# A change to a kernel

A Trainium2 kernel in Tile. Each change is traced through the code before it is run; then its result is given, and at the end why.

## The reference

~~~python
import math
import jax, jax.numpy as jnp
from jax import lax
import numpy as np
D_MODEL = 1024
BATCH = 1
SEQ = 1024
DEPTH = 2
N_A_LAYERS = DEPTH // 2
N_B_LAYERS = DEPTH - N_A_LAYERS
RET_HEADS = 4
RET_QK_DIM = D_MODEL // RET_HEADS
RET_V_DIM = 2 * RET_QK_DIM
RET_CHUNK = 128
DIFF_HEAD_DIM = 64
DIFF_HEADS = D_MODEL // (2 * DIFF_HEAD_DIM)
Q_BLOCK = 128
D_FF = ((8 * D_MODEL // 3 + 127) // 128) * 128
CONV_WIDTH = 3
ROPE_BASE = 10000.0
EPS = 1e-6
kernel_name = "yoco_retention_diffattn_convffn"
def rms_norm(x, g=None):
    xf = x.astype(jnp.float32)
    y = xf * lax.rsqrt(jnp.mean(xf * xf, axis=-1, keepdims=True) + EPS)
    if g is not None:
        y = y * g.astype(jnp.float32)
    return y.astype(x.dtype)
def rotary(x, pos):
    half = x.shape[-1] // 2
    inv = 1.0 / (ROPE_BASE ** jnp.linspace(0.0, 1.0, half, dtype=jnp.float32))
    ang = pos.astype(jnp.float32)[:, None] * inv[None, :]
    cos = jnp.cos(ang)[None, :, None, :]
    sin = jnp.sin(ang)[None, :, None, :]
    xf = x.astype(jnp.float32)
    x1, x2 = xf[..., :half], xf[..., half:]
    return jnp.concatenate([x1 * cos - x2 * sin, x1 * sin + x2 * cos], axis=-1).astype(x.dtype)
def retention(xn, w_in, w_out):
    B, S, _ = xn.shape
    H, dk, dv, C = RET_HEADS, RET_QK_DIM, RET_V_DIM, RET_CHUNK
    dt = xn.dtype
    proj = xn @ w_in
    q, k, v, g = jnp.split(proj, [H * dk, 2 * H * dk, 2 * H * dk + H * dv], axis=-1)
    pos = jnp.arange(S)
    q = rotary(q.reshape(B, S, H, dk), pos)
    k = rotary(k.reshape(B, S, H, dk), pos) * (dk ** -0.5)
    v = v.reshape(B, S, H, dv)
    log_gamma = jnp.log1p(-jnp.power(2.0, -5.0 - jnp.arange(H, dtype=jnp.float32)))
    idx = jnp.arange(C, dtype=jnp.float32)
    rel = idx[:, None] - idx[None, :]
    decay_mask = jnp.where(rel[None] >= 0,
                           jnp.exp(log_gamma[:, None, None] * jnp.maximum(rel, 0.0)[None]),
                           0.0).astype(dt)
    q_decay = jnp.exp(log_gamma[None, :] * (idx[:, None] + 1.0)).astype(dt)
    k_decay = jnp.exp(log_gamma[None, :] * (C - 1.0 - idx[:, None])).astype(dt)
    chunk_decay = jnp.exp(log_gamma * C).astype(dt)
    n = S // C
    def to_chunks(t):
        return jnp.moveaxis(t.reshape(B, n, C, H, t.shape[-1]), 1, 0)
    def step(state, qkv):
        qc, kc, vc = qkv
        s = jnp.einsum('bihd,bjhd->bhij', qc, kc) * decay_mask[None]
        inner = jnp.einsum('bhij,bjhe->bihe', s, vc)
        cross = jnp.einsum('bihd,bhde->bihe', qc * q_decay[None, :, :, None], state)
        new_state = (state * chunk_decay[None, :, None, None]
                     + jnp.einsum('bjhd,bjhe->bhde', kc * k_decay[None, :, :, None], vc))
        return new_state, inner + cross
    state0 = jnp.zeros((B, H, dk, dv), dt)
    _, out = lax.scan(step, state0, (to_chunks(q), to_chunks(k), to_chunks(v)))
    out = jnp.moveaxis(out, 0, 1).reshape(B, S, H, dv)
    out = rms_norm(out).reshape(B, S, H * dv)
    return (jax.nn.silu(g) * out) @ w_out
def diff_attention(xn, k_sh, v_sh, w_q, lam_params, subln_g, w_out, lambda_init):
    B, S, _ = xn.shape
    H, d = DIFF_HEADS, DIFF_HEAD_DIM
    q = (xn @ w_q).reshape(B, S, H, 2, d) * (d ** -0.5)
    nb = S // Q_BLOCK
    q_blocks = jnp.moveaxis(q.reshape(B, nb, Q_BLOCK, H, 2, d), 1, 0)
    lp = lam_params.astype(jnp.float32)
    lam = jnp.exp(jnp.sum(lp[0] * lp[1])) - jnp.exp(jnp.sum(lp[2] * lp[3])) + lambda_init
    kpos = jnp.arange(S)
    def block(args):
        i, qb = args
        qpos = i * Q_BLOCK + jnp.arange(Q_BLOCK)
        s = jnp.einsum('bqhcd,bkhcd->bhcqk', qb, k_sh).astype(jnp.float32)
        s = jnp.where(kpos[None, :] <= qpos[:, None], s, -jnp.inf)
        p = jax.nn.softmax(s, axis=-1)
        a = p[:, :, 0] - lam * p[:, :, 1]
        return jnp.einsum('bhqk,bkhe->bqhe', a.astype(v_sh.dtype), v_sh)
    o = lax.map(block, (jnp.arange(nb), q_blocks))
    o = jnp.moveaxis(o, 0, 1).reshape(B, S, H, 2 * d)
    o = rms_norm(o, subln_g) * (1.0 - lambda_init)
    return o.reshape(B, S, H * 2 * d) @ w_out
def conv_ffn(xn, w_up, conv_w, conv_b, w_down):
    S = xn.shape[1]
    h = xn @ w_up
    hp = jnp.pad(h, ((0, 0), (CONV_WIDTH - 1, 0), (0, 0)))
    hc = conv_b
    for j in range(CONV_WIDTH):
        hc = hc + hp[:, j:j + S] * conv_w[j]
    g, u = jnp.split(hc, 2, axis=-1)
    return (jax.nn.silu(g) * u) @ w_down
def setup_inputs(seed: int = 0) -> dict:
    key = jax.random.key(seed)
    ks = jax.random.split(key, 24)
    D, F = D_MODEL, D_FF
    ret_in = 2 * RET_HEADS * RET_QK_DIM + 2 * RET_HEADS * RET_V_DIM
    ret_v = RET_HEADS * RET_V_DIM
    diff_w = DIFF_HEADS * 2 * DIFF_HEAD_DIM
    def w(k, shape, fan_in):
        return jax.random.normal(k, shape, jnp.float32) * (fan_in ** -0.5)
    def gain(k, shape):
        return 1.0 + 0.02 * jax.random.normal(k, shape, jnp.float32)
    return {
        "x": jax.random.normal(ks[0], (BATCH, SEQ, D), jnp.float32),
        "a_norm_pre": gain(ks[1], (N_A_LAYERS, D)),
        "a_norm_post": gain(ks[2], (N_A_LAYERS, D)),
        "a_w_in": w(ks[3], (N_A_LAYERS, D, ret_in), D),
        "a_w_out": w(ks[4], (N_A_LAYERS, ret_v, D), ret_v),
        "kv_norm": gain(ks[5], (D,)),
        "w_kv": w(ks[6], (D, 2 * diff_w), D),
        "b_norm_pre": gain(ks[7], (N_B_LAYERS, D)),
        "b_norm_post": gain(ks[8], (N_B_LAYERS, D)),
        "b_w_q": w(ks[9], (N_B_LAYERS, D, diff_w), D),
        "b_lambda": 0.1 * jax.random.normal(ks[10], (N_B_LAYERS, 4, DIFF_HEAD_DIM), jnp.float32),
        "b_subln": gain(ks[11], (N_B_LAYERS, 2 * DIFF_HEAD_DIM)),
        "b_w_out": w(ks[12], (N_B_LAYERS, diff_w, D), diff_w),
        "ffn_norm_pre": gain(ks[13], (DEPTH, D)),
        "ffn_norm_post": gain(ks[14], (DEPTH, D)),
        "ffn_w_up": w(ks[15], (DEPTH, D, 2 * F), D),
        "ffn_conv_w": w(ks[16], (DEPTH, CONV_WIDTH, 2 * F), CONV_WIDTH),
        "ffn_conv_b": 0.02 * jax.random.normal(ks[17], (DEPTH, 2 * F), jnp.float32),
        "ffn_w_down": w(ks[18], (DEPTH, F, D), F),
    }
def reference(x, a_norm_pre, a_norm_post, a_w_in, a_w_out, kv_norm, w_kv,
              b_norm_pre, b_norm_post, b_w_q, b_lambda, b_subln, b_w_out,
              ffn_norm_pre, ffn_norm_post, ffn_w_up, ffn_conv_w, ffn_conv_b, ffn_w_down):
    B, S, _ = x.shape
    H, d = DIFF_HEADS, DIFF_HEAD_DIM
    k_sh = None
    v_sh = None
    for layer in range(DEPTH):
        if layer < N_A_LAYERS:
            i = layer
            h = retention(rms_norm(x, a_norm_pre[i]), a_w_in[i], a_w_out[i])
            x = x + rms_norm(h, a_norm_post[i])
        else:
            i = layer - N_A_LAYERS
            if i == 0:
                kv = rms_norm(x, kv_norm) @ w_kv
                k_flat, v_flat = jnp.split(kv, 2, axis=-1)
                k_sh = k_flat.reshape(B, S, H, 2, d)
                v_sh = v_flat.reshape(B, S, H, 2 * d)
            lambda_init = 0.8 - 0.6 * math.exp(-0.3 * layer)
            h = diff_attention(rms_norm(x, b_norm_pre[i]), k_sh, v_sh, b_w_q[i],
                               b_lambda[i], b_subln[i], b_w_out[i], lambda_init)
            x = x + rms_norm(h, b_norm_post[i])
        h = conv_ffn(rms_norm(x, ffn_norm_pre[layer]), ffn_w_up[layer],
                     ffn_conv_w[layer], ffn_conv_b[layer], ffn_w_down[layer])
        x = x + rms_norm(h, ffn_norm_post[layer])
    return x
_drawn_inputs = setup_inputs
def setup_inputs(seed=0):
    import zlib
    import numpy as np
    out = dict(_drawn_inputs(seed))
    spreads = {}
    factors = {'kv_norm': 3.107,
     'b_norm_pre': 4.824,
     'b_norm_post': 17.367,
     'b_subln': 13.553,
     'ffn_norm_post': 3.043}
    for name, (base, spread) in spreads.items():
        noise = np.random.default_rng([zlib.crc32(name.encode()), seed]).standard_normal(out[name].shape)
        drawn = base * np.exp(spread * noise) if base else spread * noise
        out[name] = __import__('jax').numpy.asarray(drawn.astype(out[name].dtype))
    for name, factor in factors.items():
        out[name] = (out[name] * factor).astype(out[name].dtype)
    return out
~~~

## The kernel

This version passes the check below. Parts that the changes do not touch are left out, as marked.

~~~python
import math
from contextlib import ExitStack
from functools import partial
import numpy as np
import concourse.bass as bass
import concourse.tile as tile
from concourse import mybir
from concourse.masks import make_identity
from concourse._compat import with_exitstack
F32 = mybir.dt.float32
F32R = mybir.dt.float32r
BF16 = mybir.dt.bfloat16
AF = mybir.ActivationFunctionType
ALU = mybir.AluOpType
AX = mybir.AxisListType
PSUM = bass.MemoryType.PSUM
DRAM = bass.MemoryType.DRAM
P = 128
S = 1024
D = 1024
NK = D // P
NS = S // P
RH = 4
DK = 256
DV = 512
CH = 512
NJ = CH // P
DH = 8
FF = 2816
NF = FF // P
NE = RH * DV // P
EPS = 1e-6
LAMBDA_INIT = 0.8 - 0.6 * math.exp(-0.3 * 1)
NEG = -1.0e30
N_BESIDE = 4
ORDERED = {mybir.EngineType.Pool, mybir.EngineType.Activation, mybir.EngineType.DVE}
def group_sizes(n):
    rest = n - 3
    return [1] * (rest % 2) + [2] * (rest // 2) + [3]
@with_exitstack
def trunk(ctx: ExitStack, tc: tile.TileContext, A, out, dbg=None):
    nc = tc.nc
    const = ctx.enter_context(tc.tile_pool(name="const", bufs=1))
    dram = ctx.enter_context(tc.tile_pool(name="dram", bufs=1, space=DRAM))
    rawp = ctx.enter_context(tc.tile_pool(name="rawp", bufs=2))
    small = ctx.enter_context(tc.tile_pool(name="small", bufs=4))
    xta = ExitStack()
    xtp = xta.enter_context(tc.tile_pool(name="xta", bufs=1))
    ident = const.tile([P, P], F32, name="ident")
    make_identity(nc, ident)
    mhalf = const.tile([P, 1], F32, name="mhalf")
    nc.vector.memset(mhalf, -0.5)
    gains4 = const.tile([P, 4, NK], F32, name="gains4")
# ... lines 54 to 58 left out
    def open_junk(pool, n):
        junk[0] = pool.tile([P, n], BF16, name="junk")
    def new_xt(pool):
        xh = [pool.tile([P, NK, 512], F32R, name=f"xh{c}", tag=f"xh{c}") for c in range(2)]
        xl = [pool.tile([P, NK, 512], F32R, name=f"xl{c}", tag=f"xl{c}") for c in range(2)]
        return xh, xl
    def load_raw(src):
        raw = rawp.tile([P, 1024], F32, name="raw")
        nc.sync.dma_start(out=raw, in_=src)
        return raw
    def split_to(hi, lo, src):
        nc.scalar.activation(out=hi, in_=src, func=AF.Copy)
        nc.vector.tensor_tensor(out=lo, in0=src, in1=hi.bitcast(F32), op=ALU.subtract)
    def load_w(pool, src, gain=None):
        raw = load_raw(src)
        if gain is not None:
            n = 1024 // gain.shape[1]
            v = raw.rearrange("p (k n) -> p k n", n=n)
            nc.gpsimd.tensor_tensor(out=v, in0=v, in1=gain.unsqueeze(2).broadcast_to([P, gain.shape[1], n]),
                                    op=ALU.mult)
        hl = pool.tile([P, 2, 1024], F32R, name="hl", tag="hl")
        split_to(hl[:, 0, :], hl[:, 1, :], raw)
        return hl
    def mm3(out, sh, sl, mh, ml, start, stop):
        nc.tensor.matmul(out, sh, mh, start=start, stop=False)
        nc.tensor.matmul(out, sh, ml, start=False, stop=False)
        nc.tensor.matmul(out, sl, mh, start=False, stop=stop)
    def rstd(ss, eps):
        r = small.tile([P, 1], F32, name="rstd")
        nc.gpsimd.tensor_scalar(out=r, in0=ss, scalar1=1.0, scalar2=eps, op0=ALU.mult, op1=ALU.add)
        nc.gpsimd.tensor_tensor(out=r, in0=r, in1=mhalf, op=ALU.pow)
        return r
    def mean_square(src, n, to=None):
        ss = small.tile([P, 1], F32, name="ss")
        nc.scalar.activation(out=junk[0][:, :src.shape[1]] if to is None else to, in_=src, func=AF.Square, scale=1.0 / math.sqrt(n), accum_out=ss)
        return ss
    def load_gain(pool, name, src):
        g = pool.tile([P, D], F32, name=name, tag=name)
        nc.sync.dma_start(out=g, in_=src.partition_broadcast(P))
        return g
    def transposed(psp, xn):
        ps = psp.tile([P, NK, P], F32, name="ps")
        for k in range(NK):
            nc.tensor.transpose(ps[:, k, :], xn[:, k * P:(k + 1) * P], ident)
        return ps
    def into_xt(ps, sb, xt):
        xh, xl = xt
        c, b = divmod(sb, 4)
        cols = slice(b * P, (b + 1) * P)
        split_to(xh[c][:, :, cols], xl[c][:, :, cols], ps)
    def finish(mm, add, pool, psp, gpost, x_old, x_new, xt, order=tuple(range(NS))):
        live = {}
        def load(sb):
            live["old", sb] = pool.tile([P, D], F32, name="xold", tag="w4")
            nc.sync.dma_start(out=live["old", sb], in_=x_old[sb])
        def at(t):
            return order[t] if 0 <= t < NS else None
        def power(key, sb):
            live[key, sb] = rstd(live.pop((key, sb)), EPS)
        def scale(sb):
            hs, t = live.pop(("hs", sb))
            nc.vector.scalar_tensor_tensor(out=t, in0=hs, scalar=live.pop(("r", sb)), in1=gpost,
                                           op0=ALU.mult, op1=ALU.mult)
            live["t", sb] = t
        def residual(sb, eng):
            t = live["t", sb]
            eng.tensor_tensor(out=t, in0=t, in1=live.pop(("old", sb)), op=ALU.add)
            if xt is None:
                nc.sync.dma_start(out=x_new[sb], in_=t)
        load(order[0])
        turned = None
        for t in range(NS + 3):
            if at(t + 1) is not None:
                load(at(t + 1))
            a, c = at(t - 1), at(t - 2) if xt is not None else None
            with tc.manual_schedule(engines=ORDERED):
                if turned is not None:
                    into_xt(*turned, xt)
                    turned = None
                if a is not None:
                    live["hs", a] = add(a, None)
                    live["r", a] = mean_square(live["hs", a][0], D)
                if c is not None:
                    live["q", c] = mean_square(live["t", c], D)
                    nc.scalar.dma_start(out=x_new[c], in_=live["t", c])
                if a is not None:
                    power("r", a)
                if c is not None:
                    power("q", c)
                if a is not None:
                    scale(a)
                if c is not None:
                    xh = live["xh", c] = pool.tile([P, D], F32, name="xhn", tag="w4")
                    nc.scalar.activation(out=xh, in_=live.pop(("t", c)), func=AF.Copy, scale=live.pop(("q", c)))
                if a is not None:
                    residual(a, nc.vector if t in (NS, NS - 1) and xt is None or t == NS else nc.gpsimd)
            if xt is None and t == NS - 1:
                break
            if t < NS:
# ... lines 158 to 160 left out
            d = at(t - 3)
            if xt is not None and d is not None:
                turned = transposed(psp, live.pop(("xh", d))), d
        if turned is not None:
            into_xt(*turned, xt)
        if xt is None:
# ... lines 167 to 171 left out
            r = small.tile([P, 1], F32, name="rstd")
# ... lines 173 to 182 left out
    def scratch(name):
        return [dram.tile([P, D], F32, name=f"{name}{sb}") for sb in range(NS)]
    def proj_t(ps, w, xt, halves=(0, 1)):
        xh, xl = xt
        for c in halves:
            for k in range(NK):
                ws = slice(k * P, (k + 1) * P)
                mm3(ps[:, c * 512:(c + 1) * 512], w[:, 0, ws], w[:, 1, ws], xh[c][:, k, :], xl[c][:, k, :],
                    k == 0, k == NK - 1)
    def proj_v(ps, wpair, xt, sb):
        xh, xl = xt
        c, b = divmod(sb, 4)
        xs = slice(b * P, (b + 1) * P)
        for k in range(NK):
            w = wpair[k // 4]
            ws = slice((k % 4) * 256, (k % 4 + 1) * 256)
            mm3(ps, xh[c][:, k, xs], xl[c][:, k, xs], w[:, 0, ws], w[:, 1, ws], k == 0, k == NK - 1)
# ... lines 200 to 202 left out
    o_ret = [dram.tile([4, P, NS, P], F32, name=f"oret{h}") for h in range(RH)]
    o_dif = scratch("odif")
    ps_pool = ExitStack()
    psp = ps_pool.enter_context(tc.tile_pool(name="ps", bufs=4, space=PSUM, reuse_waits="tile"))
    xt = new_xt(xtp)
    with ExitStack() as p1:
        hlp = p1.enter_context(tc.tile_pool(name="hlp1", bufs=3, reuse_waits="tile"))
        vpool = p1.enter_context(tc.tile_pool(name="vpool", bufs=1, reuse_waits="tile"))
        def v_tiles():
            return [[vpool.tile([P, NJ, DV], F32R, name=f"v{n}{c}") for c in range(2)] for n in "hl"]
        def v_weights(h, half):
            return [load_w(hlp, A["w_v"][2 * h + half, kh]) for kh in range(2)]
        def v_split(v, half, c, ps):
            cols = slice(half * 256, (half + 1) * 256)
            split_to(v[0][c][:, :, cols], v[1][c][:, :, cols], ps)
        def project_v(h, v, half):
            w = v_weights(h, half)
            for c in range(2):
                ps = psp.tile([P, NJ, 256], F32, name="ps")
                for j in range(NJ):
                    proj_v(ps[:, j, :], w, xt, c * NJ + j)
                v_split(v, half, c, ps)
        v0 = v_tiles()
        with tc.tile_pool(name="p0", bufs=3, side="right") as p0:
            open_junk(p0, D)
            xs = {}
            def load_x(sb):
                xs[sb] = p0.tile([P, D], F32, name="xn")
                nc.sync.dma_start(out=xs[sb], in_=x_in[sb])
            def first_norm(sb):
                xh = p0.tile([P, D], F32, name="xhn", bufs=2)
                xn = xs.pop(sb)
                r = rstd(mean_square(xn, D), EPS)
                nc.vector.scalar_tensor_tensor(out=xh, in0=xn, scalar=r, in1=gpre, op0=ALU.mult, op1=ALU.mult)
                into_xt(transposed(psp, xh), sb, xt)
# ... lines 238 to 243 left out
            for sb in range(NS):
# ... lines 245 to 249 left out
                if j == 0:
                    ps = psp.tile([P, NJ, 256], F32, name="ps")
# ... lines 252 to 254 left out
        tmp = p1.enter_context(tc.tile_pool(name="tmp1", bufs=5, reuse_waits="tile"))
        qkp = p1.enter_context(tc.tile_pool(name="qkp", bufs=1, reuse_waits="tile"))
        cos = qkp.tile([P, S], F32, name="cos")
        sin = qkp.tile([P, S], F32, name="sin")
        def rope(off, ps):
            hi = qkp.tile([P, 2, S], F32R, name=f"qk{off}h")
            lo = qkp.tile([P, 2, S], F32R, name=f"qk{off}l")
            for c in range(2):
                cs = slice(c * 512, (c + 1) * 512)
                for d, (f0, f1, op) in enumerate(((cos, sin, ALU.subtract), (sin, cos, ALU.add))):
                    a = tmp.tile([P, 512], F32, name="t2", tag="t2")
                    b = tmp.tile([P, 512], F32, name="t2", tag="t2")
# ... lines 267 to 271 left out
        def project_qk(h, off):
            ps = []
            for d in range(2):
                w = load_w(hlp, A["w_t"][off + 2 * h + d])
                if h == 0 and off == 0 and d == 1:
                    load_tables()
                ps.append(psp.tile([P, S], F32, name="ps"))
                proj_t(ps[d], w, xt)
            return rope(off, ps)
        rt = p1.enter_context(tc.tile_pool(name="rt", bufs=1, reuse_waits="tile"))
        tri = rt.tile([P, CH], BF16, name="tri")
        tabs = rt.tile([P, 3, NJ, RH], F32, name="tabs")
        identr = rt.tile([P, P], F32R, name="identr")
        def load_tables():
            nc.sync.dma_start(out=cos, in_=A["cos"])
            nc.sync.dma_start(out=sin, in_=A["sin"])
            traw = tmp.tile([P, CH], F32, name="t2", tag="t2")
            nc.sync.dma_start(out=traw, in_=A["tri"])
            nc.vector.tensor_copy(out=tri, in_=traw)
            nc.sync.dma_start(out=tabs, in_=A["tabs"])
            nc.vector.tensor_copy(out=identr, in_=ident)
        def scores(h, q, k, c):
            spots = ((0, 0, 0), (0, 512, 1), (1, 0, 2), (0, 896, 3))
            ps = [psp.tile([P, 1024], F32, name="ps") for _ in range(2)]
# ... lines 296 to 303 left out
            for t, o, j in spots:
                n = CH - j * P
                pt = rt.tile([P, 2, n], F32R, name=f"pt{j}")
                a = tmp.tile([P, 512], F32, name="t2", tag="t2")
# ... lines 308 to 313 left out
        def k_natural(h, k):
            kn = []
            for d in range(2):
                ps = psp.tile([P, NJ, P], F32, name="ps")
# ... lines 318 to 321 left out
                t = rt.tile([P, 2, NJ, P], F32R, name=f"kn{d}")
                for j in range(NJ):
                    sc = tabs[:, 1, j, h:h + 1]
                    nc.scalar.activation(out=t[:, 0, j, :], in_=ps[:, j, :], func=AF.Copy, scale=sc)
                    nc.vector.scalar_tensor_tensor(out=t[:, 1, j, :], in0=ps[:, j, :], scalar=sc,
                                                   in1=t[:, 0, j, :].bitcast(F32),
# ... lines 328 to 330 left out
        def make_state(kn, vh, vl):
            st = rt.tile([P, 2, 2, DV], F32R, name="state")
            ps = psp.tile([P, 2, DV], F32, name="ps")
            for d in range(2):
                for j in range(NJ):
                    mm3(ps[:, d, :], kn[d][:, 0, j, :], kn[d][:, 1, j, :], vh[0][:, j, :], vl[0][:, j, :],
                        j == 0, j == NJ - 1)
            split_to(st[:, 0], st[:, 1], ps)
            return st
        def outputs(h, c, pt, vh, vl, q, st):
            for pair in range(2):
                ps = psp.tile([P, 2, DV], F32, name="ps")
                for u in range(2):
                    i = 2 * pair + u
                    for j in range(i + 1):
                        isl = slice((i - j) * P, (i - j + 1) * P)
                        mm3(ps[:, u, :], pt[j][:, 0, isl], pt[j][:, 1, isl], vh[c][:, j, :], vl[c][:, j, :],
                            j == 0, st is None and j == i)
                    if st is not None:
                        qs = slice(c * CH + i * P, c * CH + (i + 1) * P)
                        for d in range(2):
                            mm3(ps[:, u, :], q[0][:, d, qs], q[1][:, d, qs], st[:, 0, d, :], st[:, 1, d, :],
                                False, d == 1)
                for u in range(2):
                    i = 2 * pair + u
                    o = tmp.tile([P, DV], F32, name="t2", tag="t2")
                    r = rstd(mean_square(ps[:, u, :], DV, o), tabs[:, 2, i, h:h + 1])
                    nc.scalar.activation(out=o, in_=ps[:, u, :], func=AF.Copy, scale=r)
                    nc.scalar.dma_start(out=o_ret[h][:, :, c * NJ + i, :].rearrange("e p n -> p e n"),
                                      in_=o.rearrange("p (e n) -> p e n", n=P))
# ... lines 361 to 372 left out
    def gated(wk, up, n_blk, w_down, fin):
        acc = [None] * NS
        def products(ps, acts, ws, sb, fs, whole=True):
            ss = slice(sb * P, (sb + 1) * P)
            for halves in ((0, 1),) if whole else ((0,), (1,)):
                for f in fs:
                    ah, al = acts[f][:, 0, ss], acts[f][:, 1, ss]
                    for a, m, n in ((ah, 0, 0), (ah, 1, 1), (al, 0, 2)):
                        for half in halves:
                            hs = slice(half * 512, (half + 1) * 512)
                            nc.tensor.matmul(ps[:, half, :], a, ws[f][:, m, hs], start=f == 0 and n == 0,
                                             stop=f == len(ws) - 1 and n == 2)
        def new_ps():
            return psp.tile([P, 2, 512], F32, name="ps")
        def flat(ps):
            return ps.rearrange("p a b -> p (a b)")
        def down(first, acts, ids):
            ws = [load_w(wk.hlp, w_down[i]) for i in ids]
            for sb in range(NS):
                ps = new_ps()
                products(ps, acts, ws, sb, range(len(ws)))
                if first:
                    acc[sb] = wk.accp.tile([P, D], F32, name="acc")
                    nc.vector.tensor_copy(out=acc[sb], in_=flat(ps))
                else:
                    nc.vector.tensor_tensor(out=acc[sb], in0=flat(ps), in1=acc[sb], op=ALU.add)
# ... lines 399 to 401 left out
        for gi, g in enumerate(sizes):
# ... lines 403 to 405 left out
            for u, i in enumerate(ids):
                acts.append(up(i))
                if u == 0 and todo is not None:
                    down(*todo)
            todo = (gi == 0, acts, ids)
# ... lines 411 to 413 left out
        EARLY = 2
# ... lines 415 to 431 left out
        def add(sb, half):
            ps, a = flat(sums[sb]), acc[sb]
            if half is not None:
                hs = slice(half * 512, (half + 1) * 512)
                ps, a = ps[:, hs], a[:, hs]
            nc.vector.tensor_tensor(out=a, in0=ps, in1=a, op=ALU.add)
            return a, a
# ... lines 439 to 441 left out
    def open_mid(wk, tag, side):
        st = wk.mid = ExitStack()
        wk.accp = st.enter_context(tc.tile_pool(name="acc" + tag, bufs=8, side=side, reuse_waits="tile"))
        wk.w4 = st.enter_context(tc.tile_pool(name="w4" + tag, bufs=6, side=side, reuse_waits="tile"))
        wk.gp = st.enter_context(tc.tile_pool(name="gp" + tag, bufs=1, side=side, reuse_waits="tile"))
        open_junk(wk.gp, D)
    def open_ops(wk, tag):
        st = wk.ops = ExitStack()
        wk.hlp = st.enter_context(tc.tile_pool(name="hlp" + tag, bufs=5, reuse_waits="tile"))
        wk.actp = st.enter_context(tc.tile_pool(name="act" + tag, bufs=3, reuse_waits="tile"))
    def ret_up(wk, xt):
        def up(e):
            w = load_w(wk.hlp, A["w_t"][16 + e])
            on = wk.w4.tile([P, NS, P], F32, name="on", tag="w4")
            nc.sync.dma_start(out=on, in_=o_ret[e // 4][e % 4])
            ps = psp.tile([P, S], F32, name="ps")
            proj_t(ps, w, xt)
            pso = psp.tile([P, S], F32, name="ps")
            for sb in range(NS):
                nc.tensor.transpose(pso[:, sb * P:(sb + 1) * P], on[:, sb, :], ident)
            sg = wk.w4.tile([P, S], F32, name="sg", tag="w4")
            nc.scalar.activation(out=sg, in_=ps, func=AF.Silu)
            nc.vector.tensor_tensor(out=sg, in0=pso, in1=sg, op=ALU.mult)
            act = wk.actp.tile([P, 2, S], F32R, name="act")
# ... lines 466 to 468 left out
    def ffn_up(wk, layer, xt, tail, w_pool=None, on_drained=None):
        cw = []
        gpre = gains4[:, 2 + layer, :]
        def conv(n, ps, hc, c0, c1):
            if not cw:
                cw.append(wk.gp.tile([P, 2 * NF, 4], F32, name="cw"))
                nc.sync.dma_start(out=cw[0], in_=A["conv"][layer])
            nc.scalar.activation(out=hc[:, c0:c1], in_=ps[:, c0:c1], func=AF.Identity, scale=cw[0][:, n, 2:3],
                                 bias=cw[0][:, n, 3:4])
            for j in (1, 2):
                b = max(c0, j)
                nc.vector.scalar_tensor_tensor(out=hc[:, b:c1], in0=ps[:, b - j:c1 - j],
                                               scalar=cw[0][:, n, 2 - j:3 - j],
                                               in1=hc[:, b:c1], op0=ALU.mult, op1=ALU.add)
        def gate(hg, hu, act, c0, c1, eng):
            cs = slice(c0, c1)
            nc.scalar.activation(out=hg[:, cs], in_=hg[:, cs], func=AF.Silu)
            eng.tensor_tensor(out=hg[:, cs], in0=hg[:, cs], in1=hu[:, cs], op=ALU.mult)
            split_to(act[:, 0, cs], act[:, 1, cs], hg[:, cs])
        def tiles():
            return [wk.w4.tile([P, S], F32, name="hc", tag="w4") for _ in range(2)]
        def up(f):
# ... lines 491 to 494 left out
            if f == 0:
                ws = [load_w(w_pool or wk.hlp, A["w_up"][layer, n], gpre) for n in ns]
                for w in ws:
                    next(tail)
                    pss.append(psp.tile([P, S], F32, name="ps"))
# ... lines 500 to 502 left out
                for ps, w in zip(pss, ws):
                    proj_t(ps, w, xt, (1,))
                if on_drained is not None:
                    on_drained()
            hc = tiles()
            for u, n in enumerate(ns):
                if f > 0:
                    w = load_w(wk.hlp, A["w_up"][layer, n], gpre)
                    pss.append(psp.tile([P, S], F32, name="ps"))
                    proj_t(pss[u], w, xt)
                conv(n, pss[u], hc[u], 0, S)
            act = wk.actp.tile([P, 2, S], F32R, name="act")
            gate(*hc, act, 0, S, nc.gpsimd)
            return act
        def up_last(ns):
            ws = [load_w(wk.hlp, A["w_up"][layer, n], gpre) for n in ns]
            hc = tiles()
            pss = [psp.tile([P, S], F32, name="ps") for _ in ns]
# ... lines 521 to 523 left out
            act = wk.actp.tile([P, 2, S], F32R, name="act")
            gate(*hc, act, 0, 512, nc.vector)
            def rest():
                for u, n in enumerate(ns):
                    proj_t(pss[u], ws[u], xt, (1,))
                    conv(n, pss[u], hc[u], 512, S)
                    if u == 1:
                        gate(*hc, act, 512, S, nc.vector)
                    yield
            return act, rest()
        return up
    def rows(w, n):
        return [w[i * P:(i + 1) * P, :] for i in range(n)]
# ... lines 537 to 545 left out
    def last(mm, add):
        xt3.append(new_xt(xtp))
        g = load_gain(wk.gp, "gpost", A["ffn_norm_post"][0])
        return finish(mm, add, wk.w4, psp, g, x1, x2, xt3[0])
    tail = gated(wk, ffn_up(wk, 0, xt, tail), NF, rows(A["w_down"][0], NF), last)
    xt = xt3[0]
    HALF = (slice(0, 64), slice(64, 128))
# ... lines 553 to 555 left out
    def qk_tiles(name):
        return [qkp.tile([P, S], F32R, name=f"{name}{c}") for c in range(2)]
    def spread_q(dst, cols, ps):
        qs, ql = dst
        for c in range(2):
            me, ot = HALF[c], HALF[1 - c]
            split_to(qs[c][me, cols], ql[me, cols], ps[me])
            nc.scalar.dma_start(out=qs[c][ot, cols].bitcast(F32), in_=qs[c][me, cols].bitcast(F32))
    def spread_k(ks, cols, ps):
        kl = qkp.tile([P, 512], F32R, name="kl", bufs=1)
        for c in range(2):
            me, ot = HALF[c], HALF[1 - c]
            split_to(ks[c][me, cols], kl[me], ps[me])
            nc.sync.dma_start(out=ks[c][ot, cols].bitcast(F32), in_=kl[me].bitcast(F32))
    def proj_half(ps, w, c):
        xh, xl = xt
        for k in range(NK):
            ws = slice(k * P, (k + 1) * P)
            mm3(ps, w[:, 0, ws], w[:, 1, ws], xh[c][:, k, :], xl[c][:, k, :], k == 0, k == NK - 1)
    COLS = (slice(0, 512), slice(512, 1024))
    wkq = [load_w(wk.hlp, A["w_kv_k"][0], gkv), load_w(wk.hlp, A["w_q"][0], gq)]
    pkq = []
    for w in wkq:
        next(tail)
        pkq.append(psp.tile([P, S], F32, name="ps"))
# ... lines 581 to 584 left out
    qkp = qk4.enter_context(tc.tile_pool(name="qk4", bufs=2, side="right", reuse_waits="tile"))
    hlp = hl4.enter_context(tc.tile_pool(name="hlp4", bufs=3, side="right", reuse_waits="tile"))
    def load_v(p):
        gv = gkv.rearrange("p (a k) -> p a k", a=2)
        return [load_w(hlp, A["w_kv_v"][p, kh], gv[:, kh, :]) for kh in range(2)]
    wv = load_v(0)
    ks = qk_tiles("ks")
    qs = qk_tiles("qs"), qkp.tile([P, S], F32R, name="ql")
    for ps, w, spread, dst in ((pkq[0], wkq[0], spread_k, ks), (pkq[1], wkq[1], spread_q, qs)):
# ... lines 594 to 599 left out
    pj = p4.enter_context(tc.tile_pool(name="pj", bufs=2, space=PSUM, reuse_waits="tile"))
    pss = p4.enter_context(tc.tile_pool(name="pss", bufs=2, space=PSUM, reuse_waits="tile"))
    pst = p4.enter_context(tc.tile_pool(name="pst", bufs=2, space=PSUM, reuse_waits="tile"))
    vp = p4.enter_context(tc.tile_pool(name="vp", bufs=2, reuse_waits="tile"))
    sp = p4.enter_context(tc.tile_pool(name="sp", bufs=4, reuse_waits="tile"))
    at = p4.enter_context(tc.tile_pool(name="at", bufs=2, reuse_waits="tile"))
    ct = p4.enter_context(tc.tile_pool(name="ct", bufs=1, reuse_waits="tile"))
    open_junk(ct, P)
    mask = ct.tile([P, S], BF16, name="mask")
    mraw = load_raw(A["mask"])
    nc.vector.tensor_copy(out=mask, in_=mraw)
    lam = ct.tile([P, 2], F32, name="lam")
    lp = rawp.tile([P, 1024], F32, name="raw")
    nc.sync.dma_start(out=lp[:, 0:256].rearrange("p (a d) -> p a d", a=4), in_=A["b_lambda"].partition_broadcast(P))
    for u in range(2):
        b0 = u * 128
        nc.vector.tensor_tensor(out=lp[:, 256 + u * 64:320 + u * 64], in0=lp[:, b0:b0 + 64],
                                in1=lp[:, b0 + 64:b0 + 128], op=ALU.mult)
    nc.vector.tensor_reduce(out=lam, in_=lp[:, 256:384].rearrange("p (a d) -> p a d", a=2), axis=AX.X, op=ALU.add)
    nc.scalar.activation(out=lam, in_=lam, func=AF.Exp)
    nc.vector.tensor_tensor(out=lam[:, 0:1], in0=lam[:, 0:1], in1=lam[:, 1:2], op=ALU.subtract)
    nc.vector.tensor_scalar(out=lam[:, 0:1], in0=lam[:, 0:1], scalar1=1.0, scalar2=LAMBDA_INIT,
                            op0=ALU.mult, op1=ALU.add)
    def v_tiles():
        return [vp.tile([P, NS, 256], F32R, name=f"v{u}") for u in "hl"]
    def v_chunk(v, w, sb):
        ps = pj.tile([P, 2, 256], F32, name="pj")
        for u in range(2):
            proj_v(ps[:, u, :], w, xt, sb + u)
        split_to(v[0][:, sb:sb + 2, :], v[1][:, sb:sb + 2, :], ps)
    def head_units(h):
        units = []
        hold = {}
        xh, xl = xt
        for name, src, gain in (("k", A["w_kv_k"], gkv), ("q", A["w_q"], gq)):
            def load(name=name, src=src, gain=gain):
                hold[name] = load_w(hlp, src[h], gain)
            for c in range(2):
                for part in range(2):
                    def run(name=name, c=c, part=part):
                        if part == 0:
                            if c == 0:
                                res = heads.setdefault(h, {})
                                res[name] = (qk_tiles("ks") if name == "k" else
                                             (qk_tiles("qs"), qkp.tile([P, S], F32R, name="ql")))
                            hold["ps"] = pj.tile([P, 512], F32, name="pj")
                        w = hold[name]
                        for k in range(4 * part, 4 * part + 4):
                            ws = slice(k * P, (k + 1) * P)
                            mm3(hold["ps"], w[:, 0, ws], w[:, 1, ws], xh[c][:, k, :], xl[c][:, k, :],
                                k == 0, k == NK - 1)
                        if part == 1:
                            (spread_k if name == "k" else spread_q)(heads[h][name], COLS[c], hold["ps"])
                    units.append((load if c == 0 and part == 0 else None, run))
        p, first = (h // 2, True) if h % 2 == 0 else ((h - 1) // 2, False)
        def load_vw():
            hold["v"] = load_v(p)
        for sb in range(4):
            def run(sb=sb):
                if first and sb == 0:
                    vs[p] = v_tiles()
                if sb % 2 == 0:
                    hold["ps"] = pj.tile([P, 2, 256], F32, name="pj")
                at = sb if first else 4 + sb
                proj_v(hold["ps"][:, sb % 2, :], hold["v"], xt, at)
                if sb % 2 == 1:
                    split_to(vs[p][0][:, at - 1:at + 1, :], vs[p][1][:, at - 1:at + 1, :], hold["ps"])
            units.append((load_vw if sb == 0 else None, run))
        return units
    def softmax_block(i, q, k):
        w = (i + 1) * P
        cols = slice(i * P, (i + 1) * P)
        l = small.tile([P, 2], F32, name="l")
        ss = []
        for c in range(2):
            ps = pss.tile([P, S], F32, name="pss")
            for n0 in range(0, w, 512):
                ns = slice(n0, min(n0 + 512, w))
                nc.tensor.matmul(ps[:, ns], q[0][c][:, cols], k[c][:, ns], start=True, stop=False)
                nc.tensor.matmul(ps[:, ns], q[1][HALF[c], cols], k[c][HALF[c], ns], start=False, stop=True)
            s = sp.tile([P, S], F32, name="s")
            m = small.tile([P, 1], F32, name="m")
            nc.vector.tensor_tensor_reduce(out=s[:, :w], in0=ps[:, :w], in1=mask[:, S - w:], scale=1.0,
                                           scalar=-3.0e38, op0=ALU.add, op1=ALU.max, accum_out=m)
            nc.gpsimd.tensor_scalar(out=m, in0=m, scalar1=-0.125, scalar2=0.0, op0=ALU.mult, op1=ALU.add)
            nc.scalar.activation(out=s[:, :w], in_=s[:, :w], func=AF.Exp, scale=0.125, bias=m,
                                 accum_out=l[:, c:c + 1])
            ss.append(s)
        rl = small.tile([P, 2], F32, name="rl")
        nc.vector.reciprocal(out=rl, in_=l)
        nc.vector.tensor_scalar(out=ss[1][:, :w], in0=ss[1][:, :w], scalar1=rl[:, 1:2], scalar2=lam[:, 0:1],
                                op0=ALU.mult, op1=ALU.mult)
        nc.vector.scalar_tensor_tensor(out=ss[0][:, :w], in0=ss[0][:, :w], scalar=rl[:, 0:1], in1=ss[1][:, :w],
                                       op0=ALU.mult, op1=ALU.subtract)
        return ss[0]
    def transpose_a(i, a, dst):
        us = slice((i % 2) * P, (i % 2 + 1) * P)
        for b0 in range(0, i + 1, 4):
            n = min(4, i + 1 - b0)
            ps = pst.tile([P, 4, P], F32, name="pst")
            for b in range(n):
                nc.tensor.transpose(ps[:, b, :], a[:, (b0 + b) * P:(b0 + b + 1) * P], ident)
            ah, al = dst[b0 // 4]
            split_to(ah[:, :n, us], al[:, :n, us], ps[:, :n, :])
    def attend(h, p, dst, v):
        hs = slice((h % 2) * P, (h % 2 + 1) * P)
        ps = pst.tile([P, 512], F32, name="pst")
        last = 2 * p + 1
        for b in range(last + 1):
            ah, al = dst[b // 4]
            cs = slice(P if b == last else 0, 256)
            mm3(ps[:, cs], v[0][:, b, hs], v[1][:, b, hs], ah[:, b % 4, cs], al[:, b % 4, cs],
                b == 0, b == last)
        ot = at.tile([P, 256], F32, name="ot", bufs=1)
        nc.vector.tensor_copy(out=ot, in_=ps[:, :256])
        return ot
    def head_out(h, p, ot):
        po = pst.tile([P, 2, P], F32, name="pst")
        for u in range(2):
            nc.tensor.transpose(po[:, u, :], ot[:, u * P:(u + 1) * P], ident)
        on = at.tile([P, 2, P], F32, name="on", bufs=1)
        for u in range(2):
            r = rstd(mean_square(po[:, u, :], P), EPS)
            nc.scalar.activation(out=on[:, u, :], in_=po[:, u, :], func=AF.Copy, scale=r)
            nc.scalar.dma_start(out=o_dif[2 * p + u][:, h * P:(h + 1) * P], in_=on[:, u, :])
    vs = {0: v_tiles()}
    for sb in range(0, NS // 2, 2):
        v_chunk(vs[0], wv, sb)
    wo = {}
    def load_wo(e):
        if e == 0:
            wo["t"] = [[xtp.tile([P, 4, D], F32R, name=f"wo{n}{u}", tag=f"x{n}{u}") for u in range(2)] for n in "hl"]
            wo["sub"] = ct.tile([P, 1], F32, name="sub")
            nc.sync.dma_start(out=wo["sub"], in_=A["b_subln"])
            nc.vector.tensor_scalar(out=wo["sub"], in0=wo["sub"], scalar1=1.0 - LAMBDA_INIT, scalar2=None,
                                    op0=ALU.mult)
        raw = load_raw(A["b_w_out"][e * P:(e + 1) * P, :])
        nc.gpsimd.tensor_scalar(out=raw, in0=raw, scalar1=wo["sub"], scalar2=0.0, op0=ALU.mult, op1=ALU.add)
        split_to(wo["t"][0][e // 4][:, e % 4, :], wo["t"][1][e // 4][:, e % 4, :], raw)
    h_dif = [dram.tile([P, D], F32, name=f"hdif{sb}") for sb in range(N_BESIDE)]
    bes = {}
    def beside_load(sb):
        bes["on"] = ob.tile([P, D], F32, name="on")
        nc.sync.dma_start(out=bes["on"], in_=o_dif[sb])
    def beside_turn(sb):
        ot = bes["ot", sb] = ob.tile([P, 2, DH, P], F32R, name="ot", bufs=2)
        for u in range(2):
            es = slice(4 * u, 4 * u + 4)
            ps = pst.tile([P, 4, P], F32, name="pst")
            for e in range(4):
                nc.tensor.transpose(ps[:, e, :], bes["on"][:, (4 * u + e) * P:(4 * u + e + 1) * P], ident)
            split_to(ot[:, 0, es], ot[:, 1, es], ps)
    def beside_mm(sb):
        ot = bes.pop(("ot", sb))
        hs = ob.tile([P, D], F32, name="hs")
        for half in range(2):
            cols = COLS[half]
            ps = pj.tile([P, 512], F32, name="pj")
            for e in range(DH):
                mm3(ps, ot[:, 0, e, :], ot[:, 1, e, :], wo["t"][0][e // 4][:, e % 4, cols],
                    wo["t"][1][e // 4][:, e % 4, cols], e == 0, e == DH - 1)
            nc.scalar.activation(out=hs[:, cols], in_=ps, func=AF.Copy)
        nc.scalar.dma_start(out=h_dif[sb], in_=hs)
    heads = {0: {"q": qs, "k": ks}}
    UNITS = (1, 1, 1, 1, 2, 2, 2, 2)
    AHEAD = 3
    LAST_FILL = {0: ((load_wo, 0), (load_wo, 1)), 1: ((load_wo, 2), (load_wo, 3)),
                 2: ((load_wo, 4), (load_wo, 5)), 3: ((load_wo, 6), (load_wo, 7)),
                 4: ((beside_load, 0),), 5: ((beside_turn, 0), (beside_load, 1)),
                 6: ((beside_mm, 0), (beside_turn, 1), (beside_load, 2)), 7: ((beside_mm, 1), (beside_turn, 2), (beside_load, 3))}
    units = [u for h in range(1, DH) for u in head_units(h)]
    loaded = ran = 0
    def next_unit():
        nonlocal loaded, ran
        while loaded < min(len(units), ran + 1 + AHEAD):
            if units[loaded][0] is not None:
                units[loaded][0]()
            loaded += 1
        units[ran][1]()
        ran += 1
    prev = done = pv = None
    order = tc.manual_schedule(engines={mybir.EngineType.PE})
    order.__enter__()
    for h in range(DH):
        q, k = heads[h]["q"], heads[h]["k"]
        if h == DH - 1:
            hl4.close()
            ob = hl4.enter_context(tc.tile_pool(name="ob", bufs=1, side="right", reuse_waits="tile"))
        for i in range(NS):
            if i % 2 == 0:
                dst = [(at.tile([P, 4, 256], F32R, name="ath"), at.tile([P, 4, 256], F32R, name="atl"))
                       for _ in range((i + 1) // 4 + 1)]
            a = softmax_block(i, q, k)
            if pv is not None:
                head_out(*pv)
                pv = None
            work = []
            if h < DH - 1:
                for _ in range(UNITS[i]):
                    work.append(next_unit)
            else:
                work = [partial(fn, arg) for fn, arg in LAST_FILL[i]]
            for u in range(max(1, len(work))):
                if u < len(work):
                    work[u]()
                if u == 0 and done is not None:
                    pv = done[:2] + (attend(*done),)
                    done = None
            if prev is not None:
                ph, pi, pa, pd = prev
                transpose_a(pi, pa, pd)
                if pi % 2 == 1:
                    done = (ph, pi // 2, pd, vs[ph // 2])
            prev = (h, i, a, dst)
    ph, pi, pa, pd = prev
    transpose_a(pi, pa, pd)
    if pv is not None:
        head_out(*pv)
    beside_mm(2)
    beside_turn(3)
    ot = attend(ph, pi // 2, pd, vs[ph // 2])
    beside_mm(3)
    head_out(ph, pi // 2, ot)
    order.__exit__(None, None, None)
    p4.close()
    hl4.close()
    qk4.close()
    psp = ps_pool.enter_context(tc.tile_pool(name="ps", bufs=4, space=PSUM, reuse_waits="tile"))
    xtb = ctx.enter_context(tc.tile_pool(name="xtb", bufs=1, side="right", reuse_waits="tile"))
    p5 = ExitStack()
    w5 = p5.enter_context(tc.tile_pool(name="w5", bufs=5, side="right", reuse_waits="tile"))
    t5 = p5.enter_context(tc.tile_pool(name="t5", bufs=2, side="right", reuse_waits="tile"))
    g5 = p5.enter_context(tc.tile_pool(name="g5", bufs=1, side="right", reuse_waits="tile"))
    o5s = ExitStack()
    o5 = o5s.enter_context(tc.tile_pool(name="o5", bufs=3, reuse_waits="tile"))
    open_junk(g5, D)
    gpost = load_gain(g5, "gpost", A["b_norm_post"])
    xt = new_xt(xtb)
    heads_t = {}
    sums = {}
    def load_o(sb):
        on = o5.tile([P, D], F32, name="on", bufs=2)
        nc.sync.dma_start(out=on, in_=o_dif[sb])
        ot = o5.tile([P, 2, D], F32R, name="ot", tag="hl")
        split_to(ot[:, 0], ot[:, 1], transposed(psp, on).rearrange("p a b -> p (a b)"))
        heads_t[sb] = ot
    def mm(sb):
        if sb < N_BESIDE:
            sums[sb] = t5.tile([P, D], F32, name="t")
            nc.sync.dma_start(out=sums[sb], in_=h_dif[sb])
            return
        if sb == N_BESIDE:
            load_o(sb)
        ot = heads_t.pop(sb)
        ps = psp.tile([P, 2, 512], F32, name="ps")
        for half in range(2):
            hs = slice(half * 512, (half + 1) * 512)
            for e in range(DH):
                wh, wl = wo["t"][0][e // 4][:, e % 4, hs], wo["t"][1][e // 4][:, e % 4, hs]
                es = slice(e * P, (e + 1) * P)
                mm3(ps[:, half, :], ot[:, 0, es], ot[:, 1, es], wh, wl, e == 0, e == DH - 1)
            if half == 0 and sb + 1 < NS:
                load_o(sb + 1)
        sums[sb] = ps.rearrange("p a b -> p (a b)")
    def add(sb, half):
        hs = sums.pop(sb)
        return hs, hs if sb < N_BESIDE else t5.tile([P, D], F32, name="t")
    tail = finish(mm, add, w5, psp, gpost, x2, x3, xt, (0, 1, 4, 2, 3, 5, 6, 7))
    wk = Work()
    def drained():
        o5s.close()
        xta.close()
        p5.close()
        open_ops(wk, "b")
        open_mid(wk, "b", "right")
    def last(mm, add):
        g = load_gain(wk.gp, "gpost", A["ffn_norm_post"][1])
        return finish(mm, add, wk.w4, psp, g, x3, x_out, None)
    tail = gated(wk, ffn_up(wk, 1, xt, tail, o5, drained), NF, rows(A["w_down"][1], NF), last)
    for _ in tail:
        pass
    wk.mid.close()
    wk.ops.close()
    ps_pool.close()
def layout(inputs):
    a = {k: np.asarray(v) for k, v in inputs.items()}
    f32 = np.float32
    c = np.ascontiguousarray
    def col_blocks(w):
        n = w.shape[1] // P
        return c(w.reshape(NK, P, n, P).transpose(2, 1, 0, 3).reshape(n, P, NK * P))
    def v_blocks(w):
        n = w.shape[1] // 256
        return c(w.reshape(2, 4, P, n, 256).transpose(3, 0, 2, 1, 4).reshape(n, 2, P, 1024))
    w_in = a["a_w_in"][0]
    w_kv = a["w_kv"]
    r = {
        "x": c(a["x"][0]),
        "a_norm_pre": c(a["a_norm_pre"][0]),
        "a_norm_post": c(a["a_norm_post"][0]),
        "w_t": col_blocks(np.concatenate([w_in[:, :2048], w_in[:, 4096:]], axis=1)),
        "w_v": v_blocks(w_in[:, 2048:4096]),
        "a_w_out": c(a["a_w_out"][0]),
        "kv_norm": c(a["kv_norm"].reshape(NK, P).T),
        "b_norm_pre": c(a["b_norm_pre"].reshape(NK, P).T),
        "w_kv_k": col_blocks(w_kv[:, :1024]),
        "w_kv_v": v_blocks(w_kv[:, 1024:]),
        "w_q": col_blocks(a["b_w_q"][0]),
        "b_norm_post": c(a["b_norm_post"][0]),
        "b_lambda": c(a["b_lambda"][0]),
        "b_subln": c(a["b_subln"].reshape(P, 1)),
        "b_w_out": c(a["b_w_out"][0]),
        "ffn_norm_pre": c(a["ffn_norm_pre"].reshape(2, NK, P).transpose(0, 2, 1)),
        "ffn_norm_post": c(a["ffn_norm_post"]),
        "w_up": np.stack([col_blocks(w) for w in a["ffn_w_up"]]),
        "w_down": c(a["ffn_w_down"]),
        "conv": c(np.concatenate([a["ffn_conv_w"], a["ffn_conv_b"][:, None]], axis=1)
                  .reshape(2, 4, 2 * NF, P).transpose(0, 3, 2, 1)),
    }
    inv = (f32(1.0) / np.power(f32(10000.0), np.linspace(0.0, 1.0, P, dtype=f32))).astype(f32)
    ang = (np.arange(S, dtype=f32)[None, :] * inv[:, None]).astype(f32)
    r["cos"] = np.cos(ang.astype(np.float64)).astype(f32)
    r["sin"] = np.sin(ang.astype(np.float64)).astype(f32)
    r["tri"] = (np.arange(CH)[None, :] >= np.arange(P)[:, None]).astype(f32)
# ... lines 924 to 932 left out
def kernel(**inputs):
    import concourse.bacc as bacc
    from concourse.bass_utils import run_bass_kernel_spmd
    nc = bacc.Bacc("TRN2", target_bir_lowering=False, num_devices=1)
    arrays = {f"in_{k}": v for k, v in layout(inputs).items()}
    A = {k[3:]: nc.dram_tensor(k, v.shape, mybir.dt.from_np(v.dtype), kind="ExternalInput").ap()
         for k, v in arrays.items()}
    out = nc.dram_tensor("out", (1, S, D), F32, kind="ExternalOutput").ap()
    with tile.TileContext(nc) as tc:
        trunk(tc, A, out)
    r = run_bass_kernel_spmd(nc, [arrays], core_ids=[0])
    return r.results[0]["out"]
~~~

## The check

Each version is built for the chip and then run in the instruction-level simulator with its race detector on. The run must end, and the outputs must be finite and agree with the reference within bounds. A version can fail by a data race, a semaphore race, a deadlock, NaN or inf, wrong values, a read of memory that it has not written, or a refusal by the build. The simulator fills memory that was never written with NaN and refuses most reads of bytes that still belong to an earlier tile. Tile gives a tile its slot at its first write; tiles of one tag take their slots in the order in which the code first writes them, while other ready work may be reordered; a deadlock over slots is found when the kernel is built.

## Change 1, to the kernel above

~~~diff
--- before.py
+++ after.py
@@ -711,7 +711,7 @@
             mm3(ps[:, cs], v[0][:, b, hs], v[1][:, b, hs], ah[:, b % 4, cs], al[:, b % 4, cs],
                 b == 0, b == last)
         ot = at.tile([P, 256], F32, name="ot", bufs=1)
-        nc.vector.tensor_copy(out=ot, in_=ps[:, :256])
+        nc.scalar.activation(out=ot, in_=ps[:, :256], func=AF.Copy)
         return ot
     def head_out(h, p, ot):
         po = pst.tile([P, 2, P], F32, name="pst")
@@ -790,9 +790,6 @@
                 dst = [(at.tile([P, 4, 256], F32R, name="ath"), at.tile([P, 4, 256], F32R, name="atl"))
                        for _ in range((i + 1) // 4 + 1)]
             a = softmax_block(i, q, k)
-            if pv is not None:
-                head_out(*pv)
-                pv = None
             work = []
             if h < DH - 1:
                 for _ in range(UNITS[i]):
@@ -802,6 +799,9 @@
             for u in range(max(1, len(work))):
                 if u < len(work):
                     work[u]()
+                if u == 0 and pv is not None:
+                    head_out(*pv)
+                    pv = None
                 if u == 0 and done is not None:
                     pv = done[:2] + (attend(*done),)
                     done = None
~~~

### Trace

1. The hunks, in order.
   - Hunk 1, in `attend`: the copy of `ps[:, :256]` (tag `pst`, PSUM) into `ot` (pool `at`, [128,256] F32, bufs=1) moves from the Vector engine to an activation Copy on the Scalar engine.
   - Hunk 2, in the head loop: `head_out(*pv)` leaves the place just after `softmax_block`.
   - Hunk 3: `head_out(*pv)` goes after `work[0]()` at u == 0 and before `attend(*done)`. It touches `po` (`pst`, bufs=2), `on` (`at`, bufs=1), `rstd`/`ss` (`small`), and `o_dif`.

2. Hunk 1, legality. `nc.scalar.activation(out=ot, in_=ps[:, :256], func=AF.Copy)` reads 256 fp32 of PSUM and writes fp32 SBUF. `head_out` already contains `activation(out=on[:, u, :], in_=po[:, u, :], func=AF.Copy, scale=r)`, with the same memory pair. The shapes agree: 128 by 256 on both sides. The Trainium skill's PSUM page lets ScalarE read any dtype there. The engine converts to fp32 internally, and Copy of fp32 keeps the value. All 256 columns are written: b = 0 covers columns 0..255 with start.

3. Does Copy need a table that competes with Exp? Copy is among the filler functions present in every table set, so the value does not depend on switching.

4. Is `pv` still consumed before `attend` overwrites it? The body runs with u = 0 always, since `range(max(1, len(work)))` has at least one trip. At u = 0 the order is `work[0]()`, `head_out`, `attend`. So `pv` is emptied and then set again, and no head is lost.

5. Slot of `ot`, bufs=1. `attend` writes `ot`; `head_out` transposes it on PE. Trips for head 0: i = 0 gives prev. At i = 1, transpose of block 0 is traced. At i = 2, transpose of block 1 sets done (p = 0). At i = 3, attend(p = 0) writes `ot` and sets pv. At i = 4, work[0], then `head_out(p = 0)` reads it; done is set again at the end of i = 4. At i = 5, attend(p = 1) writes the next `ot`. The read is traced before the next first write, so the slot can be released.

6. Slots of `pst`, bufs=2, with PE in manual order. At u = 0 the order of first writes is now: whatever `work[0]` takes, `po`, then `attend`'s ps. In an even trip i = 4, `done` is None: `po` follows `work[0]`, and then `transpose_a` of block 3. Can PE wait on a slot whose release needs later PE work? `po` is released by Scalar reads that depend only on the two transposes and the `rstd` chain. `attend`'s ps is released by the Scalar copy, which also needs `ot`'s slot, freed by the earlier `head_out` transposes. All lie earlier in PE order.

7. Does `work[0]` with `beside_*` change that? For h = 7, i = 4: `beside_load(0)` is work[0], reading `o_dif[0]`, while pv carries the pair finished at i = 3. At i = 3, done is from head 7 p = 0 (transpose of block 1 ran at i = 2). So pv = (7, 0), and `head_out(7, 0)`, which writes `o_dif[0]` and `o_dif[1]` columns 896..1023, now comes at i = 4, u = 0, after `work[0]()`.

8. Is the read of `o_dif[0]` before its write, then? Before the change, `head_out(7, 0)` ran after `softmax_block(4)` and before `beside_load(0)`. Now `nc.sync.dma_start(out=bes["on"], in_=o_dif[sb])` is traced first and the write of `o_dif[0][:, 896:1024]` second. Tile derives dependencies in traced order, so the load waits only for heads 0..6; the later write becomes write-after-read. On this run the 128 columns of head 7 have never been written: `o_dif = scratch("odif")`, bufs=1 DRAM with distinct names, and only `head_out` writes it in the printed lines. The simulator fills those bytes with NaN.

9. The next loads. i = 5: work is `beside_turn(0)`, `beside_load(1)`; by then (7, 0) is written, so `o_dif[1]` is complete. i = 6: `beside_mm(0)` first, then `head_out(7, 1)` at u = 0, then `beside_load(2)` at u = 2, in order. i = 7: `beside_load(3)`, after that. Only sb = 0 is hit.

10. What follows from the stale block? `beside_turn(0)` transposes all eight 128-column blocks, head 7 included, and `beside_mm(0)` contracts them into `h_dif[0]`, used for x3. Does the check name this an unwritten read or a NaN? The DMA itself reads memory never written, at i = 4, before any arithmetic; a simulator that only fills NaN would meet it as NaN in the transposed data and downstream.

11. Weighing. No race: Tile orders both accesses by traced order. No cycle appeared in steps 5 and 6. The certain fault is the load of `o_dif[0]` ahead of head 7's write. It happens on every schedule. Since never-written memory is filled with NaN, the failure is forecast to show first as NaN; a report of an unwritten read is the close alternative.

Verdict before the run: it produces NaN or inf (chance of passing: 4 in 100).

### Result

The version produced NaN or inf.

~~~text
NonfiniteError: odif0_109 has 16384 nan elements, 12.5%
~~~

## Trying a fix

Step 8 found it: `odif0_109` is `o_dif[0]`, and 16384 NaN elements are 128 rows by head 7's 128 columns, 12.5% of 128 by 1024. `beside_load(0)` must follow `head_out`; second place in its trip supplies that and keeps the moved `head_out`.

~~~diff
--- before.py
+++ after.py
@@ -765,6 +765,6 @@
     AHEAD = 3
     LAST_FILL = {0: ((load_wo, 0), (load_wo, 1)), 1: ((load_wo, 2), (load_wo, 3)),
-                 2: ((load_wo, 4), (load_wo, 5)), 3: ((load_wo, 6), (load_wo, 7)),
-                 4: ((beside_load, 0),), 5: ((beside_turn, 0), (beside_load, 1)),
+                 2: ((load_wo, 4), (load_wo, 5)), 3: ((load_wo, 6),),
+                 4: ((load_wo, 7), (beside_load, 0)), 5: ((beside_turn, 0), (beside_load, 1)),
                  6: ((beside_mm, 0), (beside_turn, 1), (beside_load, 2)), 7: ((beside_mm, 1), (beside_turn, 2), (beside_load, 3))}
     units = [u for h in range(1, DH) for u in head_units(h)]
~~~

At i = 4 of head 7 the order becomes `load_wo(7)`, `head_out(7, 0)`, `beside_load(0)`, so the load waits for the complete row block. Loads 1 to 3 already follow their writes. `load_wo(7)` still precedes `beside_mm(0)` at i = 6, and `raw` tiles keep their order; no tile or slot is added. The remaining risk is a schedule-dependent fault that the NaN hid, which looks small. Chance of passing: 93 in 100.

The patched version passed the check.

The run confirms the cure: the NaN is gone and no other fault shows; the patched version was not run on a chip. The one dependency that the patch adds is the missing one, of `beside_load(0)` on the write in `head_out(7, 0)`. In the code `load_wo(7)` also comes one trip later, still ahead of `head_out(7, 0)` and of `beside_mm(0)`. The moved copy and the moved `head_out` passed together; neither was run alone. The printed lines show no other place to mend.

## Why change 1 failed

Tile derives dependencies from the order of the code: a read waits only for writes traced before it, and a write traced later waits for the read. The kernel before the change had the same `LAST_FILL`, but called `head_out` before any work, so the order held. A chip would be harmed too (not run): by the code the load precedes the write, so it takes whatever those DRAM bytes held.

The trace in hindsight. The forecast of the change was right. Step 8 decided it, after step 7 placed `head_out(7, 0)` behind `beside_load(0)` at i = 4; step 9 holds as well, and the patched version, which of the four `beside_load` calls moves only that of block 0, bears it out. One clause is off: step 10 expected a simulator that only fills NaN to meet it in the transposed data and downstream. The message reports it in the DRAM tile itself, the source of the load. Steps 8 and 11 took the NaN fill from the check's statement, which the message bears out. The word "only" in step 6 is too strong: the activation Copy that reads `po` also waits for the one slot of `on`, which the stores of the earlier `head_out` to `o_dif` free; those lie earlier in the code, so the finding of no cycle stands.

To carry over. When a producer call is moved behind filler work in a software-pipelined loop, list which filler reads its output and check, trip by trip, that the write still comes earlier in code order, because Tile orders a read only behind writes already traced.
